# A change to a kernel

A Trainium2 kernel in raw Bass. Each change is traced through the code before it is run; then its result is given, and at the end why.

## The inputs

From the reference program:

~~~python
D_MODEL = 1024
BATCH = 1
SEQ = 1024
DEPTH = 1
MIX_WIDTH = D_MODEL
PLE_DIM = 256
DA_WIDTH = MIX_WIDTH // 2
DA_HEADS = 4
DA_V_DIM = DA_WIDTH // DA_HEADS
DA_HEAD_DIM = DA_V_DIM // 2
ROT_DIM = DA_HEAD_DIM // 4
ROPE_THETA = 500000.0
Q_BLOCK = 128
HG_WIDTH = MIX_WIDTH - DA_WIDTH
HG_HEADS = 4
HG_KEY_DIM = HG_WIDTH // HG_HEADS
HG_VAL_DIM = HG_WIDTH // HG_HEADS
CHUNK = 64
D_FF = 2816
CONV_WIDTH = 3
EPS = 1e-6
IN_SPLIT_SIZES = (
    DA_HEADS * 2 * DA_HEAD_DIM,
    DA_HEADS * 2 * DA_HEAD_DIM,
    DA_HEADS * DA_V_DIM,
    HG_HEADS * HG_KEY_DIM,
    HG_HEADS * HG_KEY_DIM,
    HG_HEADS * HG_KEY_DIM,
    HG_HEADS * HG_VAL_DIM,
    HG_HEADS * HG_VAL_DIM,
)
IN_COLS = sum(IN_SPLIT_SIZES)
IN_SPLIT_POINTS = tuple(int(c) for c in np.cumsum(IN_SPLIT_SIZES)[:-1])
HEAD_DIM = 64
CONV_HEADS = 4
ATTN_HEADS = 8
SGU_HEADS = 4
CONV_W = CONV_HEADS * HEAD_DIM
ATTN_W = ATTN_HEADS * HEAD_DIM
SGU_W = SGU_HEADS * HEAD_DIM
D_MIX = CONV_W + ATTN_W + SGU_W
def setup_inputs(seed=0):
    out = dict(first_inputs(seed))
    for name, value in second_inputs(seed + 1).items():
        if name != "x":
            out[name + "_2"] = value
    return out
def setup_inputs(seed=0):
    import zlib
    import numpy as np
    out = dict(_drawn_inputs(seed))
    spreads = {}
    factors = {'lam_q1': 64.0,
     'hg_lb_gamma': 3.104,
     'ffn_conv_b': 5.149,
     'norm_ple_g': 6.537,
     'q_norm_g_2': 5.144,
     'k_norm_g_2': 7.132,
     'sgu_norm_g_2': 6.376,
     'sgu_b_2': 4.696,
     'norm3_g_2': 36.358}
    for name, (base, spread) in spreads.items():
        noise = np.random.default_rng([zlib.crc32(name.encode()), seed]).standard_normal(out[name].shape)
        drawn = base * np.exp(spread * noise) if base else spread * noise
        out[name] = jnp.asarray(drawn.astype(out[name].dtype))
    for name, factor in factors.items():
        out[name] = (out[name] * factor).astype(out[name].dtype)
    return out
~~~

## The kernel

This version passes the check below. Parts that the changes do not touch are left out, as marked.

~~~python
import itertools
from contextlib import ExitStack
import numpy as np
import concourse.bass as bass
from concourse import mybir
F32 = mybir.dt.float32
F32R = mybir.dt.float32r
I32 = mybir.dt.int32
ALU = mybir.AluOpType
ACT = mybir.ActivationFunctionType
AX_X = mybir.AxisListType.X
P = 128
T = 1024
HALF = 512
KT = 8
# ... lines 16 to 75 left out
B_OF = ("T4", "T1", "T3", "B11", "T2", "B21", "B22")
# ... lines 77 to 91 left out
class Plan:
    def __init__(self, turn, n_pairs, depths, prior, orders):
        self.turn, self.n_pairs = turn, n_pairs
        m0 = [sum(depths[:g]) for g in range(len(depths))]
        self.groups = [list(range(m, m + d)) for m, d in zip(m0, depths)]
# ... lines 97 to 108 left out
        self.index = {kind: n for n, kind in enumerate(self.kinds)}
        self.depth_of = {m: jj for ms in self.groups for jj, m in enumerate(ms)}
        self.group_of = {m: g for g, ms in enumerate(self.groups) for m in ms}
        self.slot = [[o for first, o in orders if n >= first][-1][n % 4] for n in range(self.entries)]
        self.before = [max([m for m in range(n) if self.slot[m] == self.slot[n]], default=None)
                       for n in range(self.entries)]
# ... lines 115 to 120 left out
        for g, ms in enumerate(self.groups):
# ... lines 122 to 152 left out
        for ms in self.groups:
            for jj, m in enumerate(ms):
# ... lines 155 to 190 left out
SEGS = [seg for j in range(KT) for seg in
# ... lines 192 to 200 left out
def da_slots(h):
# ... lines 202 to 204 left out
    return [[steps.pop(0) for _ in range(n)] for n in (1, 1, 0) + (1, 2, 1) * (KT - 1) + (1, 1, 0)]
# ... lines 206 to 212 left out
def hg_slots(h):
    steps = filling(*hg_fill(h), 1)[0]
    counts = (5, 6, 3, 3, 2, 3, 2, 4, 2, 1, 2, 1, 2, 3, 2, 2, 2, 3)
    slots = [[steps.pop(0) for _ in range(n)] for n in counts]
    return slots
def out_fill():
    steps = filling(U_OUT, KT, 1, HEADS, 0, 51)[0]
    counts = (2, 5, 4, 3, 3, 3, 3, 3, 3, 3, 3, 3, 2, 3, 2, 2, 2, 2)
    return [[steps.pop(0) for _ in range(n)] for n in counts]
# ... lines 222 to 227 left out
def sb_slots(p):
# ... lines 229 to 233 left out
    return [[steps.pop(0) for _ in range(m)] for m in counts]
S_SUM = 13
def bass_two_blocks(nc, io):
    ctx = ExitStack()
    with ctx:
        def at(name, cols, off, dt=F32, parts=P):
            shape = [parts, *cols] if isinstance(cols, tuple) else [parts, cols]
            return nc.alloc_sbuf_tensor_at(name, shape, dt, offset=SBUF_BASE + off)
        def sem(name):
            return ctx.enter_context(nc.semaphore(name))
        KB = 1024
# ... lines 245 to 263 left out
        VEC_END = CST + 928 + (4 * NVEC + 31) // 32 * 32
        der = at("der", NDER, VEC_END)
        SM_END = VEC_END + (4 * NDER + 31) // 32 * 32
        rows = at("rows", (2, 16), SM_END)
        dsum = at("dsum", (2, 2, KT), SM_END + 128)
        rsm = at("rsm", P, SM_END + 256)
        guard = at("guard", P, SM_END + 256 + 512)
        one = cst[:, 0:1]
        invf = cst[:, 4:5]
        lower_rows, upper_rows = cst[:, 72:104], cst[:, 56:88]
        heads = (cst[:, 24:56], cst[:, 8:40])
        S0 = 64 * KB
        spread = at("spread", T, -15 * KB)
        spread_g = at("spread_g", T, (64 + 48) * KB)
        xpart = [at(f"part{k}", T, (16 + 4 * k if k < 4 else 32 + 4 * k) * KB) for k in range(KT)]
        ma_hi = [at(f"ma_hi{k}", T, o * KB, F32R) for k, o in enumerate((-15, -11, -7, 64))]
        ma_lo = [at(f"ma_lo{k}", T, (128 + 4 * k) * KB, F32R) for k in range(HEADS)]
        mg_hi = [at(f"mg_hi{k}", T, S0 + o * KB, F32R) for k, o in enumerate((8, 12, 36, 52))]
        mg_lo = [at(f"mg_lo{k}", T, S0 + o * KB, F32R) for k, o in enumerate((4, 32, 48, 24))]
        dq = [at("dq_even", (2, T), S0), at("dq_odd", (2, T), 144 * KB)]
        dqs = [[at(f"dqs{m}_even", T, (152 + 4 * m) * KB, F32R) for m in range(2)],
# ... lines 285 to 292 stand in the diff
        de1 = at("de1", T, S0 + 24 * KB)
        dwt = at("dwt", (2, HALF), S0 + 32 * KB)
        cosm = at("cosm", T, S0 + 40 * KB)
        sinm = at("sinm", T, S0 + 44 * KB)
        ang = at("ang", T, S0 + 49 * KB)
        ang2 = at("ang2", 64, S0 + 53 * KB)
        ang0 = at("ang0", 64, S0 + 53 * KB + 256)
        angt = at("angt", 64, S0 + 53 * KB + 512)
        third_hi = at("third_hi", T, S0 + 24 * KB, F32R)
        third_lo = at("third_lo", T, S0 + 32 * KB, F32R)
        other_q = dvt[:, :, :].rearrange("p c e -> p (c e)")
        posi = at("posi", 64, S0 + 57 * KB, mybir.dt.int32)
        turn_ = [at("turn_sin", 64, S0 + 58 * KB), at("turn_cos", 64, S0 + 58 * KB + 256),
                 at("turn_neg", 64, S0 + 58 * KB + 512)]
        hq = [at("hq_even", T, S0), at("hq_odd", T, TMP)]
        hz = [[at("hzf_even", T, S0 + 4 * KB), at("hzb_even", T, S0 + 8 * KB)],
              [at("hzf_odd", T, TMP + 4 * KB), at("hzb_odd", T, TMP + 8256 + 4096)]]
        hv = at("hv", T, S0 + 12 * KB)
        hg = at("hg", T, S0 + 16 * KB)
        hvt = at("hvt", (KT, P), S0 + 20 * KB)
        hk = at("hk", (2, T), S0 + 24 * KB)
# ... lines 314 to 350 left out
        p_raw = [at(f"p_raw{k}", T, S0 + o * KB) for k, o in enumerate((32, 56))]
        e_hi = at("e_hi", (PT, T), S0 + 40 * KB, F32R)
        e_lo_ = [at(f"e_lo_{k}", T, S0 + o * KB, F32R) for k, o in enumerate((32, 56))]
# ... lines 354 to 358 left out
        class Operands:
            def __init__(self, name, places, squares, ring_at, stage_at, raw_at, sum_at):
                self.comb = [[at(f"{name}_comb{n}{j}", (4, HALF), pl[n] * KB, F32R) for n in range(2)]
                             for j, pl in enumerate(places)]
                self.stage = [at(f"{name}_stage{j}", (4, HALF), pl[1] * KB) for j, pl in enumerate(places)]
                self.lower = [[at(f"{name}_lower{n}{j}", T, pl[2 + n] * KB, F32R) for n in range(2)]
                              for j, pl in enumerate(places)]
                self.first = [[at(f"{name}_first{n}{j}", HALF, pl[4 + n] * KB, F32R) for n in range(2)]
                              for j, pl in enumerate(places)]
                self.square = [at(f"{name}_square{t}", T, squares[t] * KB) for t in range(2)]
                self.ring = [[at(f"{name}_ring{n}{r}", (3, HALF), o[n] * KB, F32R) for n in range(2)]
                             for r, o in enumerate(ring_at)]
                self.wait_ = [at(f"{name}_wait{r}", (3, HALF), o * KB) for r, o in enumerate(stage_at)]
                self.raw = [quarter] + [[at(f"{name}_raw{jj}{i}", HALF, o * KB)[:, :] for i, o in enumerate(os)]
                                        for jj, os in enumerate(raw_at)]
                self.sums = [asum, chunk] + [at(f"{name}_sum{jj}", HALF, o * KB) for jj, o in enumerate(sum_at)]
# ... lines 375 to 410 left out
        pieces = (slice(0, HALF), slice(HALF, HALF + HALF // 2), slice(HALF + HALF // 2, T))
        def ring(tile, r):
            return tile[:, r // 2, r % 2 * HALF:(r % 2 + 1) * HALF]
        ps = ctx.enter_context(nc.psum_tensor("ps", [P, 8, HALF], F32))
# ... lines 415 to 436 left out
        ss_ready = sem("ss_ready")
        ss_zero = sem("ss_zero")
        st_sum = sem("st_sum")
        st_var = sem("st_var")
        st_root = sem("st_root")
        st_inv = sem("st_inv")
        st_bc = sem("st_bc")
        fac_out = sem("fac_out")
        fac_in = sem("fac_in")
        qk_fac_out = sem("qk_fac_out")
        qk_fac_in = sem("qk_fac_in")
        guarded = sem("guarded")
        rstd_ready = sem("rstd_ready")
        dve_step = sem("dve_step")
        act_step = sem("act_step")
        x_done = sem("x_done")
        xf_ready = sem("xf_ready")
        pos_in = sem("pos_in")
        pool_step = sem("pool_step")
        ang_ready = sem("ang_ready")
        cs_ready = sem("cs_ready")
# ... lines 458 to 465 stand in the diff
        lam_exp = sem("lam_exp")
        swapped = sem("swapped")
        qk_ready = sem("qk_ready")
        v_tr = sem("v_tr")
        v_ready = sem("v_ready")
        scored = sem("scored")
        max_ready = sem("max_ready")
        exp_done = sem("exp_done")
        w_ready = sem("w_ready")
        w_tr = sem("w_tr")
        wt_ready = sem("wt_ready")
        o_mm = sem("o_mm")
        o_half = sem("o_half")
        o_out = sem("o_out")
        o_sq = sem("o_sq")
        mix_ready = sem("mix_ready")
        hmask_in = sem("hmask_in")
        sig_done = sem("sig_done")
        ksum_ready = sem("ksum_ready")
        q_first = sem("q_first")
        k_decayed = sem("k_decayed")
# ... lines 487 to 554 left out
        qk_high = sem("qk_high")
# ... lines 556 to 561 left out
        def _(sp_):
# ... lines 563 to 575 left out
            for n, order in enumerate((2, 0, 1)):
                sp_.wait_ge(cs_ready, n + 1)
                sp_.dma_start(rope[order].rearrange("f (b t) -> (f b) t", t=64), turn_[order][:, :]
                              ).then_inc(cs_out, 16)
            sp_.wait_ge(cs_clear, 3)
            sp_.wait_ge(cs_out, 48)
            for n, m, r in ((2, sinm, 0), (0, sinm, 8), (2, sinm, 64), (0, sinm, 72), (1, cosm, 0),
                            (1, cosm, 8), (1, cosm, 64), (1, cosm, 72)):
                sp_.dma_start(m[r:r + 8, :], rope[n]).then_inc(cs_in, 16)
            sp_.wait_ge(acc_free, half_no(U_DA, 1))
            for r in (0, 64):
                sp_.dma_start(ang[r:r + 8, :], dq[0][r + 8:r + 16, 1, :]).then_inc(swapped, 16)
                sp_.dma_start(ang[r + 8:r + 16, :], dq[0][r:r + 8, 1, :]).then_inc(swapped, 16)
            def swap_rows(h, i):
                t = 1 - i
                sp_.wait_ge(acc_free, half_no(U_DA + 3 * h + i, 1))
                if i:
                    sp_.wait_ge(qk_ready, 2 * h + 1)
                elif h > 1:
                    sp_.wait_ge(st_sum, N_DA + h - 1)
                else:
                    sp_.wait_ge(qk_ready, 2)
                for r in (0, 64):
                    sp_.dma_start(ang[r:r + 8, :], dq[h % 2][r + 8:r + 16, t, :]).then_inc(swap_dma, 16)
# ... lines 600 to 609 stand in the diff
                sp_.dma_start(factors[i], rsm[0:P:16, :]).then_inc(fac_out, 16)
                sp_.wait_ge(fac_out, 16 * (i + 1))
                sp_.wait_ge(mix_ready, i)
                if i >= HEADS:
                    sp_.wait_ge(decayed, 14 * (i - HEADS + 1))
                sp_.dma_start((spread_g if i >= HEADS else spread)[:, :], factors[i].rearrange("(o c) t -> o (c t)", o=1).to_broadcast([P, T])
                              ).then_inc(fac_in, 16)
            for u in range(5, 7):
                load_mix(u)
            for h in range(1, HEADS):
                swap_rows(h, 0)
                load_mix(U_DA + 3 * h + 4)
                if h > 1:
                    spread_factors(N_DA + h - 2)
                swap_rows(h, 1)
                load_mix(U_DA + 3 * h + 5)
                pad_queries(h)
                load_mix(U_DA + 3 * h + 6)
            spread_factors(N_DA + HEADS - 2)
            def weights(name, u0, n, cols=(T, T), first=0, skip=0):
                src = io[name]
# ... lines 631 to 736 left out
            def feed_forward_weights(ff, of, first, second, p_name, emb_name, u0):
# ... lines 738 to 763 left out
                for g, ms in enumerate(ff.groups):
# ... lines 765 to 784 left out
                        src = qk_factors[p - 1, :, 2 * t + hh, :].rearrange("(o r) c -> o r c", o=1)
                        sp_.dma_start(spread_qk[64 * hh:64 * hh + 64, t, :].rearrange("p (r c) -> p r c", r=4),
                                      src.to_broadcast([64, 4, T // 4])).then_inc(qk_fac_in, 16)
            for u in range(U_SB, U_OUT2):
                p, t = divmod(u - U_SB, 3)
                if t == 2 and 2 <= p <= HEADS:
                    spread_qk_factors(p - 1)
                sp_.wait_ge(w_split, u - 1)
                sp_.dma_start(w_raw[:, u % 2, :], io["w_mix2"][u - U_SB]).then_inc(w_in[u % 2], 16)
            weights("w_out2", U_OUT2, KT)
            feed_forward_weights(FF2, of2, "w_f1", "w_f2", "p2", "w_ple2", U_PLE2)
            weights("w_ple2", U_PLE2, KT, first=1, skip=NE)
            sp_.wait_ge(x_done, 2 * KT + 2)
            sp_.dma_start(io["out"][:, KT - 1, pieces[2]], x[:, KT - 1, pieces[2]]).then_inc(out_done, 16)
            sp_.wait_ge(out_done, 16 * (KT + 2))
        @block.gpsimd
        def _(pool):
            pool.memset(der[:, DER["zero"]:DER["zero"] + 1], 0.0).then_inc(der_ready, 1)
            pool.wait_ge(der_ready, 1)
            zero = der[:, DER["zero"]:DER["zero"] + 1]
            pool.memset(sinm[:, :], 0.0).then_inc(cs_clear, 1)
# ... lines 806 to 813 stand in the diff
                        if calm:
                            pool.wait_ge(w_ready, calm[0])
                        pool.wait_ge(w_in[s], 16 * (turn + 1))
                        pool.wait_ge(acc_full, half_no(u - 2, 1))
                        nc.gpsimd.tensor_tensor(w_hi[:, s, 0:cols[s]], w_raw[:, s, 0:cols[s]],
                                                zero.to_broadcast([P, cols[s]]), ALU.add).then_inc(w_hi_done, 1)
                    pool.wait_ge(w_hi_done, u + 1)
                    if calm:
                        pool.wait_ge(w_ready, calm[1])
                    nc.gpsimd.tensor_tensor(w_lo[:, s, 0:cols[s]], w_raw[:, s, 0:cols[s]],
                                            w_hi[:, s, 0:cols[s]].bitcast(F32), ALU.subtract).then_inc(w_split, 1)
                if u0 == 0:
                    for u in range(n, U_HG + 5):
                        one_unit(u, u % 2, u // 2, False, da_calm(u) if u > 5 else None)
                else:
                    with pool.Fori(0, n // 2, 1) as i:
                        for s in range(2):
                            one_unit(u0 + 2 * i + s, s, u0 // 2 + i, False)
            def split_ahead(u):
                s = u % 2
                pool.wait_ge(w_in[s], 16 * (u // 2 + 1))
# ... lines 835 to 948 left out
            def step(ins):
                ins.then_inc(pool_step, 1)
                pool_steps[0] += 1
                pool.wait_ge(pool_step, pool_steps[0])
            def table(n, off):
# ... lines 954 to 960 left out
                for source, part in zip((a, dst, dst), TURN):
# ... lines 962 to 965 left out
            def first_low(u, hi, lo):
                pool.wait_ge(w_hi_done, u + 1)
                nc.gpsimd.tensor_tensor(lo, w_raw[:, u % 2, :], hi.bitcast(F32), ALU.subtract).then_inc(w_split, 1)
# ... lines 969 to 990 left out
        def _(pe):
            mm = nc.tensor.matmul
            def k_step(u, hf, k, s, hi, lo, nk, bank=None, free=None, at_=None):
# ... lines 994 to 1001 left out
                cols = slice(hf * HALF, hf * HALF + HALF)
                wh, wl = w_hi[:, s, k * P:(k + 1) * P], w_lo[:, s, k * P:(k + 1) * P]
                mm(ps[:, bank, :], wh, hi[:, k, cols], start=(n == 0), stop=False)
                mm(ps[:, bank, :], wh, lo[:, k, cols], start=False, stop=False)
                last = mm(ps[:, bank, :], wl, hi[:, k, cols], start=False, stop=(n == nk - 1))
# ... lines 1007 to 1009 left out
            def gemm_half(u, hf, s, hi, lo, nk, wait_k=None, first=0, end=None):
                for k in range(first, nk if end is None else end):
                    if wait_k:
                        wait_k(k)
                    k_step(u, hf, k, s, hi, lo, nk)
# ... lines 1015 to 1017 left out
            def fill_out(slot):
                for u, hf, k in slot:
# ... lines 1020 to 1029 left out
                    cols = slice(hf * HALF, hf * HALF + HALF)
                    wh, wl = w_hi[:, u % 2, k * P:(k + 1) * P], w_lo[:, u % 2, k * P:(k + 1) * P]
                    mm(out, wh, ma_hi[k][:, cols], start=(k == 0), stop=False)
                    mm(out, wh, ma_lo[k][:, cols], start=False, stop=False)
                    last = mm(out, wl, ma_hi[k][:, cols], start=False, stop=(k == HEADS - 1))
                    if k == HEADS - 1:
                        last.then_inc(acc_full, 1)
            def gated_half(u, hf, k):
# ... lines 1038 to 1042 left out
                cols = slice(hf * HALF, hf * HALF + HALF)
                wh, wl = w_hi[:, u % 2, k * P:(k + 1) * P], w_lo[:, u % 2, k * P:(k + 1) * P]
                mm(ps[:, bank, :], wh, mg_hi[k][:, cols], start=(k == 0), stop=False)
                mm(ps[:, bank, :], wh, mg_lo[k][:, cols], start=False, stop=False)
                last = mm(ps[:, bank, :], wl, mg_hi[k][:, cols], start=False, stop=(k == HEADS - 1))
                if k == HEADS - 1:
                    last.then_inc(acc_full, 1)
            def gemm(u, s, hi, lo, nk, wait_k=None):
                gemm_half(u, 0, s, hi, lo, nk, wait_k)
                gemm_half(u, 1, s, hi, lo, nk)
            def gemm_loop(u0, n, hi, lo, nk, wait_k=None, first=0):
                with pe.Fori(first, n // 2, 1) as i:
                    for s in range(2):
                        gemm(u0 + 2 * i + s, s, hi, lo, nk, wait_k if s == 0 else None)
            def head_sums(bank=7):
                for g, src in enumerate((c_buf, ss)):
                    for r in range(4):
                        last = mm(ps[32 * r:32 * r + 32, bank, 0:256], heads[g], src[:, 256 * r:256 * r + 256],
                                  start=g == 0, stop=g == 1, skip_group_check=True)
                last.then_inc(st_sum, 1)
            def head_bcast(n):
                pe.wait_ge(st_inv, n + 1)
                for g, bank in enumerate((4, 2)):
                    for r in (0, 2, 1, 3):
                        rows_ = slice(64 * (r // 2), 64 * (r // 2) + 64)
                        for hh in range(2):
                            at_ = 32 * r + 16 * g + 8 * hh
                            last = mm(ps[64 * hh:64 * hh + 64, bank + r // 2, 256 * (r % 2):256 * (r % 2) + 256],
                                      ident[rows_, at_:at_ + 1].to_broadcast([64, 64]), hsm[rows_, :],
                                      start=True, stop=True)
                last.then_inc(st_bc, 1)
            def row_sums(*sources, first=0, more=False):
                for n, src in enumerate(sources):
                    ends = n + 1 == len(sources)
                    for half, ones in enumerate((lower_rows, upper_rows)):
                        for r in range(4):
                            c = 2 * r + half
                            last = mm(ps[32 * r:32 * r + 32, 7, first:first + P], ones, src[:, c * P:(c + 1) * P],
                                      start=half == 0 and n == 0, stop=half == 1 and ends and not more,
                                      skip_group_check=True)
                if more:
                    for r in range(4):
                        last = mm(ps[32 * r:32 * r + 32, 7, first:first + P], guard[:, 32 * r:32 * r + 32],
# ... lines 1086 to 1091 left out
            def row_bcast(n, bank, src=rsm):
                pe.wait_ge(st_inv, n + 1)
                for c in (0, 4, 1, 5, 2, 6, 3, 7):
                    rows_ = slice(64 * (c // 4), 64 * (c // 4) + 64)
                    last = mm(ps[:, bank + c // 4, (c % 4) * P:(c % 4 + 1) * P],
                              ident[rows_, 16 * c:16 * c + 1].to_broadcast([64, P]), src[rows_, :],
# ... lines 1098 to 1104 left out
            def product_step(ff, of, q, i, j, bank, start, stop, done):
                r = ff.place(ff.entry(q, i))
                w = slice(j * P, (j + 1) * P)
                wh, wl = ring(w_hi, r)[:, w], ring(w_lo, r)[:, w]
                hi, lo = of.block(B_OF[i], j, 0), of.block(B_OF[i], j, 1)
                mm(ps[:, bank, :], wh, hi, start=start, stop=False, skip_group_check=True)
                mm(ps[:, bank, :], wh, lo, start=False, stop=False, skip_group_check=True)
                last = mm(ps[:, bank, :], wl, hi, start=False, stop=stop, skip_group_check=True)
# ... lines 1113 to 1131 left out
            def downward(ff, of, g, at_):
# ... lines 1133 to 1141 left out
                for jj, m in enumerate(ms):
# ... lines 1143 to 1145 left out
                    hi, lo = (of.ring[n % 3][t][:, jj, :] for t in range(2))
                    for c in range(4):
# ... lines 1148 to 1150 left out
                        w = slice(c * P, (c + 1) * P)
                        wh, wl = ring(w_hi, r)[:, w], ring(w_lo, r)[:, w]
                        ends = jj == len(ms) - 1
                        mm(out, wh, hi, start=(jj == 0 and at_ in (0, 1, 4, 5)), stop=False, skip_group_check=True)
                        mm(out, wh, lo, start=False, stop=False, skip_group_check=True)
                        last = mm(out, wl, hi, start=False, stop=(ends and at_ not in (0, 1, 4)),
# ... lines 1157 to 1159 left out
            def embed(ff, v):
                n = ff.pair0 + ff.n_pairs - 1
                for h in range(2):
                    r = ff.place(ff.emb_entry(v, h))
                    pe.wait_ge(e_lo, ff.emb_entry(v, h) + 1)
                    for t in range(2):
                        for hf in range(2):
# ... lines 1167 to 1175 left out
                            c = slice(hf * HALF, (hf + 1) * HALF)
                            out = ps[:, ff.emb_bank(e), :]
                            w = [slice((PT * t + k) * P, (PT * t + k + 1) * P) for k in range(PT)]
                            for k in range(PT):
                                if e == 0:
                                    pe.wait_ge(p_hi, 2 * ff.turn + k + 1)
                                mm(out, ring(w_lo, r)[:, w[k]], e_hi[:, k, c], start=(k == 0), stop=False)
                                mm(out, ring(w_hi, r)[:, w[k]], e_hi[:, k, c], start=False, stop=False)
                            for k in range(PT):
                                if e == 0:
                                    pe.wait_ge(p_lo, 2 * ff.turn + k + 1)
                                last = mm(out, ring(w_hi, r)[:, w[k]], e_lo_[k][:, c], start=False,
# ... lines 1188 to 1228 left out
            def first_steps(u, k, free=None):
                def pair(hf, i):
                    t = slice(hf * HALF, (hf + 1) * HALF)
                    w = slice(k * P, (k + 1) * P)
                    mm(ps[:, 2 * u + hf, :], (w_hi, w_hi, w_lo)[i][:, u, w], (a_hi, a_lo, a_hi)[i][:, k, t],
# ... lines 1234 to 1244 left out
            def third_step(hf, k):
                cols, w = slice(hf * HALF, hf * HALF + HALF), slice(k * P, (k + 1) * P)
                out = ps[:, (4, 7)[hf], :]
                mm(out, third_hi[:, w], a_hi[:, k, cols], start=(k == 0), stop=False)
                mm(out, third_hi[:, w], a_lo[:, k, cols], start=False, stop=False)
                last = mm(out, third_lo[:, w], a_hi[:, k, cols], start=False, stop=(k == KT - 1))
# ... lines 1251 to 1262 left out
                else:
                    second_step(k - 1)
            pe.wait_ge(param_in, 32)
            pe.wait_ge(ss_ready, KT)
            row_sums(ss)
            second_step(KT - 1)
            pe.wait_ge(w_split, U_DA + 3)
            for k in range(2):
                third_step(0, k)
            row_bcast(N_MIX, 5)
            for hf in range(2):
                for k in range(0 if hf else 2, KT):
                    third_step(hf, k)
            pe.wait_ge(lam_ready, 1)
            pe.wait_ge(rstd_ready, 1)
            mm(ps[:, 5, 0:2], one[0:64, :].to_broadcast([64, P]), der[0:64, DER["lamp"]:DER["lamp"] + 2],
               start=True, stop=True).then_inc(lam_mm, 1)
            def scores(h, qt, m):
                g = KT * h + qt
                t = slice(qt * P, (qt + 1) * P)
                if g:
                    pe.wait_ge(exp_done, 2 * (g - 1) + m + 1)
                for hf in range(2):
# ... lines 1286 to 1294 stand in the diff
                if g or r:
                    pe.wait_ge(wt_ready, 2 * g + r)
                for c in range(4):
                    last = nc.tensor.transpose(ps[:, 6, c * P:(c + 1) * P],
                                               de0[:, g % 2, (4 * r + c) * P:(4 * r + c + 1) * P],
                                               ident[:, :])
                last.then_inc(w_tr, 1)
            def weigh(h, qt, r):
                g = KT * h + qt
                if qt == 4 and r == 0:
                    pe.wait_ge(o_out, 2 * h + 1)
                pe.wait_ge(wt_ready, 2 * g + r + 1)
                for c in range(4):
                    last = mm(ps[:, 7, (qt % 4) * P:(qt % 4 + 1) * P], dvt[:, 4 * r + c, :],
                              dwt[:, r, c * P:(c + 1) * P], start=(r == 0 and c == 0), stop=(r == 1 and c == 3))
                last.then_inc(o_mm if r else o_half, 1)
            def values_turned(h):
                pe.wait_ge(acc_free, half_no(U_DA + 3 * h + 2, 1))
                pe.wait_ge(exp_done, 2 * KT * h)
                transposes(dv, 4, v_tr)
            for hf in range(2):
                for k in range(KT):
                    k_step(U_DA + 3, hf, k, 1, a_hi, a_lo, KT, hf, half_no(U_DA, 1))
            pe.wait_ge(lam_exp, 1)
            values_turned(0)
# ... lines 1320 to 1326 stand in the diff
                    scores(h, qt, 0)
                    fill(slots[3 * qt])
                    if qt == 0:
                        if h:
                            values_turned(h)
                        fill(slots[1])
                        pe.wait_ge(v_ready, h + 1)
                        scores(h, 0, 1)
                        if h:
                            da_sums(h - 1)
                        fill(slots[2])
                        continue
                    scores(h, qt, 1)
                    turn_weights(h, qt - 1, 0)
                    if qt > 1:
                        weigh(h, qt - 2, 1)
                    fill(slots[3 * qt + 1])
                    turn_weights(h, qt - 1, 1)
                    weigh(h, qt - 1, 0)
                    fill(slots[3 * qt + 2])
                turn_weights(h, KT - 1, 0)
# ... lines 1348 to 1354 left out
            for h in range(HEADS):
# ... lines 1356 to 1369 left out
                for c in range(KT):
                    last = mm(ps[:, 4 + c // 4, (c % 4) * P:(c % 4 + 1) * P], hatt[:, c * P:(c + 1) * P],
# ... lines 1372 to 1376 left out
                for l in range(LEVELS):
                    for g in range(2):
# ... lines 1379 to 1384 left out
                        for c in range(4 * g, 4 * g + 4):
                            for b in range(0, P, size):
                                last = mm(ps[b:b + size, (4, 2)[l % 2] + g, (c % 4) * P + b:(c % 4) * P + b + size],
# ... lines 1388 to 1392 left out
                for d in range(2):
# ... lines 1394 to 1403 left out
                    for c in range(KT):
                        last = mm(ps[:, 4 + c // 4, (c % 4) * P:(c % 4 + 1) * P], hkd[:, c, :],
# ... lines 1406 to 1412 left out
                for c in range(KT):
                    t = slice(c * P, (c + 1) * P)
# ... lines 1415 to 1419 left out
                    for n, (lhs, rhs) in enumerate(parts):
                        last = mm(ps[:, 6 + c // 4, (c % 4) * P:(c % 4 + 1) * P], lhs, rhs,
# ... lines 1422 to 1442 left out
            def embedding(n, q0, h0, u0, turn):
                if not turn:
                    pe.wait_ge(e_out, KT + 6)
                for at_, k in enumerate(KFIN):
# ... lines 1447 to 1498 left out
            def logits(p, n):
                j, k0, w, _ = SEGS[n]
                s = NSEG * p + n
                for hh in range(2):
                    if s >= 2:
                        pe.wait_ge(sa_done, 2 * (s - 2) + hh + 1)
                    r = slice(64 * hh, 64 * hh + 64)
                    mm(ps[:, 2 + 2 * (s % 2) + hh, 0:w], sk[p % 2][r, 0, j * P:(j + 1) * P],
# ... lines 1507 to 1516 left out
            def values(p, n):
# ... lines 1518 to 1522 left out
                for b in range(w // P):
                    for hh in range(2):
                        r = slice(64 * hh, 64 * hh + 64)
                        last = mm(ps[r, 7, (j % 4) * P:(j % 4 + 1) * P], svt[:, k0 // P + b, r],
# ... lines 1527 to 1586 left out
            def gate_mix(j):
# ... lines 1588 to 1590 left out
                for hh in range(2):
                    for c in range(KT):
                        last = mm(ps[:, 4 + 2 * hh + c // 4, (c % 4) * P:(c % 4 + 1) * P], gvt[:, j, c, :],
# ... lines 1594 to 1637 left out
        def _(dve):
# ... lines 1639 to 1642 left out
            def step(ins):
                ins.then_inc(dve_step, 1)
                steps[0] += 1
                dve.wait_ge(dve_step, steps[0])
# ... lines 1647 to 1726 left out
                    tt(ss[:, :], sq[:, 0, 0:T], sq[:, 1, 0:T], ALU.add).then_inc(ss_ready, 2)
                else:
                    dve.wait_ge(ss_ready, k)
                    tt(ss[:, :], ss[:, :], sq[:, k % 2, 0:T], ALU.add).then_inc(ss_ready, 1)
            dve.wait_ge(vec_in, 16)
            first_low(0)
            dve.wait_ge(w_hi_done, 1)
            tt(w_lo[:, 0, :], w_raw[:, 0, :], w_hi[:, 0, :].bitcast(F32), ALU.subtract).then_inc(w_split, 1)
            first_low(1)
            first_low(2)
            angles()
            first_sum(1)
            for k in range(3, KT):
                first_low(k)
                first_sum(k - 1)
            first_sum(KT - 1)
            row_inverse(N_MIX, 1.0 / T)
            products()
            dve.wait_ge(rstd_ready, 1)
            leave(U_DA, dq[0][:, 1, :])
            leave(U_DA + 1, dq[0][:, 0, :], 0, 2)
# ... lines 1748 to 1754 stand in the diff
                ts(rows[:, m, 1:2], rows[:, m, 0:1], -0.125, None, ALU.mult).then_inc(max_ready, 1)
            def combine(h, qt):
                g = KT * h + qt
                r = g % 2
                dve.wait_ge(exp_done, 2 * g + 2)
                step(nc.vector.reciprocal(rows[:, r, 5:6], dsum[:, h % 2, 1, qt:qt + 1]))
                step(stt(rows[:, r, 6:7], rows[:, r, 5:6], dcol("neg_lam"), dsum[:, h % 2, 0, qt:qt + 1],
                         ALU.mult, ALU.mult))
                stt(de0[:, r, :], de1[:, :], rows[:, r, 6:7], de0[:, r, :], ALU.mult,
                    ALU.add).then_inc(w_ready, 1)
            def turn_first(t):
                dve.wait_ge(acc_free, half_no(U_DA + 1 - t, 1))
                tt(de0[0:80, t, :], dq[0][0:80, t, :], cosm[0:80, :], ALU.mult).then_inc(dve_step, 1)
                steps[0] += 1
            def rotate_first(t):
                other = ang[0:80, :] if t else other_q[0:80, :]
                dve.wait_ge(swapped if t else swap_dma, 64)
                step(tt(other, other, sinm[0:80, :], ALU.mult))
                tt(dq[0][0:80, t, :], de0[0:80, t, :], other, ALU.add).then_inc(qk_ready, 1)
                dve.wait_ge(qk_ready, 2 - t)
            def rotate(h, t, part):
                qk, other = dq[h % 2][0:80, t, :], ang[0:80, :]
                if part == 0:
                    dve.wait_ge(swap_dma, 64 * (2 * h + 1 - t))
                    step(tt(other, other, sinm[0:80, :], ALU.mult))
                elif part == 1:
                    step(tt(qk, qk, cosm[0:80, :], ALU.mult))
                else:
                    tt(qk, qk, other, ALU.add).then_inc(qk_ready, 1)
# ... lines 1784 to 1792 stand in the diff
                dve.wait_ge(fac_in, 16 * (h + 1))
                stt(mix[:, h, :], mix[:, h, :], dcol("subln"), spread[:, :], ALU.mult,
                    ALU.mult).then_inc(mix_ready, 1)
            turn_first(1)
            turn_first(0)
            leave_half(U_DA + 2, 0, dv[:, :], 4)
            dve.wait_ge(dve_step, steps[0])
            rotate_first(1)
            rotate_first(0)
            for t in (1, 0):
                for m in range(2):
                    low(0, t, m)
            leave_half(U_DA + 2, 1, dv[:, :], 7)
            bounds()
            leave(U_DA + 3, dq[1][:, 1, :])
            for h in range(HEADS):
                u_next = da_fill(h)[0]
                slots = da_slots(h)
                if h + 1 < HEADS:
                    next_ = [dq[(h + 1) % 2][:, 0, :], dv[:, :], dq[h % 2][:, 1, :] if h + 2 < HEADS else hq[0][:, :]]
                else:
# ... lines 1814 to 1858 left out
            def mix_low(k, lo, hi):
                dve.wait_ge(f_hi, F_MIX + k + 1)
                tt(lo[:, :], mix[:, k, :], hi[:, :].bitcast(F32), ALU.subtract).then_inc(f_lo, 1)
            def add_part(slot):
                for u, hf in finished(slot, HEADS):
                    k, c = u - U_OUT, slice(hf * HALF, (hf + 1) * HALF)
# ... lines 1865 to 1871 left out
            for h in range(HEADS):
# ... lines 1873 to 1894 left out
                for d in range(2):
# ... lines 1896 to 1901 left out
                    ins = tt(hqd[:, 1 - d, :], hqh[:, :], hf_[:, d, :], ALU.mult)
                ins.then_inc(q_first, 1)
# ... lines 1904 to 1970 left out
                for d in range(2):
# ... lines 1972 to 1976 left out
                    for a, c in zip(order[:-1], order[1:]):
                        kv = ps[:, 4 + a // 4, (a % 4) * P:(a % 4 + 1) * P]
                        dst = hk[:, d, c * P:(c + 1) * P]
                        if a == order[0]:
                            ins = nc.vector.tensor_copy(dst, kv)
                        else:
                            ins = stt(dst, hk[:, d, a * P:(a + 1) * P],
                                      far[:, first + KT * d + a:first + KT * d + a + 1], kv, ALU.mult, ALU.add)
                        if c == order[-1]:
                            ins.then_inc(state_ready, 1)
                        else:
                            step(ins)
# ... lines 1989 to 2003 left out
            def add_to_x(u, k, old=None, bank=0):
                for hf in range(2):
                    c = slice(hf * HALF, (hf + 1) * HALF)
# ... lines 2007 to 2112 left out
            def block_low(ff, of, n):
                g = n // 7
                if g < len(ff.groups):
                    d = len(ff.groups[g])
                    hi, lo = of.ring[n % 3]
                    dve.wait_ge(block_hi, ff.block0 + n + 1)
                    tt(lo[:, 0:d, :], of.wait_[n % 2][:, 0:d, :], hi[:, 0:d, :].bitcast(F32),
# ... lines 2120 to 2125 left out
            def downs(ff, of, h, gain):
# ... lines 2127 to 2134 left out
                for g in range(len(ff.groups)):
                    for at_ in range(7):
                        if g + 1 == len(ff.groups) and at_ == 6:
                            for j in range(2):
                                r = slice(2 * j, 2 * j + 2)
# ... lines 2140 to 2142 left out
                            for j in range(2):
                                r = slice(2 * j, 2 * j + 2)
# ... lines 2145 to 2200 left out
            def gated_tile(q):
# ... lines 2202 to 2219 left out
                ins = tt(uv[:, 1, :], upper if q else uv[:, 1, :], rstd[:, HALF:T], ALU.mult)
                if q:
                    step(ins)
                else:
                    ins.then_inc(gated, 1)
# ... lines 2225 to 2227 left out
                if q in (2, 4, 6, 8):
                    differences(slice(q // 2 - 1, q // 2))
# ... lines 2230 to 2251 left out
            def embedding(u0, turn, rs):
# ... lines 2253 to 2257 left out
                for k in range(KT - 1 if turn else KT):
# ... lines 2259 to 2266 left out
                    for hf in range(2):
                        c = slice(hf * HALF, (hf + 1) * HALF)
                        dve.wait_ge(pg_sig, 2 * (KT * turn + k) + hf + 1)
                        ins = tt(c_buf[:, c], emb[k][:, c], pad_a[:, 0, c], ALU.mult)
                        if hf == 0:
                            ins.then_inc(dve_step, 1)
                            steps[0] += 1
                        else:
                            step(ins)
# ... lines 2276 to 2323 left out
            def remains(p, n, hh):
                _, _, w, masked = SEGS[n]
# ... lines 2326 to 2335 left out
            def weights(p, n, hh):
                _, _, w, masked = SEGS[n]
# ... lines 2338 to 2353 left out
            for t, gain in enumerate((dcol("qn"), col("kn"))):
# ... lines 2355 to 2357 left out
            for p in range(HEADS):
# ... lines 2359 to 2364 left out
                for n in range(NSEG + 1):
# ... lines 2366 to 2375 left out
                    if p + 1 < HEADS and n == NSEG - 1:
                        dve.wait_ge(qk_fac_in, 64 * (p + 1))
                        for t, gain in enumerate((dcol("qn"), col("kn"))):
# ... lines 2379 to 2389 left out
            def gate_bias(j):
                dve.wait_ge(gs_mm, j + 1)
                for hh in range(2):
                    r = slice(64 * hh, 64 * hh + 64)
# ... lines 2394 to 2454 left out
            for q in range(FF2.n_pairs):
                if q in (2, 3):
                    differences(slice(2 * q - 4, 2 * q - 2))
# ... lines 2458 to 2465 left out
        def _(act):
            def av(out, in_, f, **kw):
                return nc.scalar.activation(out, in_, f, **kw)
            steps = [0]
            def step(ins):
                ins.then_inc(act_step, 1)
                steps[0] += 1
                act.wait_ge(act_step, steps[0])
# ... lines 2474 to 2543 left out
            for r in (0, 64):
                act.dma_start(other_q[r:r + 8, :], dq[0][r + 8:r + 16, 0, :]).then_inc(swap_dma, 16)
                act.dma_start(other_q[r + 8:r + 16, :], dq[0][r:r + 8, 0, :]).then_inc(swap_dma, 16)
# ... lines 2547 to 2561 left out
                av(dwt[:, r, :], ps[:, 6, :], ACT.Copy).then_inc(wt_ready, 1)
                if r == 0 and qt == 4:
                    output_half(h, 0)
            def output_half(h, hf):
                act.wait_ge(o_mm, KT * h + 4 * hf + 4)
                av(mix[:, h, hf * HALF:(hf + 1) * HALF], ps[:, 7, :], ACT.Copy).then_inc(o_out, 1)
            def high_q(h, m):
                act.wait_ge(qk_ready, 2 * h + 2)
                r = slice(64 * m, 64 * m + 64)
                av(dqs[h % 2][m][r, :], dq[h % 2][r, 0, :], ACT.Copy).then_inc(qk_high, 1)
            def high_k(h, m):
                act.wait_ge(qk_ready, 2 * h + 1)
                r, o = slice(64 * m, 64 * m + 64), slice(64 * (1 - m), 64 * (1 - m) + 64)
                if h:
                    av(dkk[h % 2][m][o, :], dq[h % 2][r, 1, :], ACT.Copy)
                av(dkk[h % 2][m][r, :], dq[h % 2][r, 1, :], ACT.Copy).then_inc(qk_high, 1)
            def value_rows(h):
                act.wait_ge(v_tr, h + 1)
                if h:
                    act.wait_ge(o_mm, KT * h)
                av(dvt[:, :, :], banks(4).rearrange("p (c e) -> p c e", c=KT), ACT.Copy).then_inc(v_ready, 1)
            for m in range(2):
# ... lines 2584 to 2597 stand in the diff
                    if qt == 1:
                        turned(h, 0, 0)
                    for m in range(2):
                        exps(h, qt, m)
                        if qt > 1 or qt and m:
                            turned(h, qt - 1, m)
                    if qt == 1 and h:
                        row_sqrt(N_DA + h - 1)
                    if qt in (3, 4) and h + 1 < HEADS:
                        high_k(h + 1, qt - 3)
                    elif qt in (5, 6) and h + 1 < HEADS:
                        high_q(h + 1, qt - 5)
                turned(h, KT - 1, 0)
                turned(h, KT - 1, 1)
                if h + 1 < HEADS:
                    act.wait_ge(qk_ready, 2 * h + 4)
                output_half(h, 1)
                act.wait_ge(o_out, 2 * h + 2)
                if h:
                    act.wait_ge(st_sum, N_DA + h)
                av(ang[:, :], mix[:, h, :], ACT.Square).then_inc(o_sq, 1)
            act.dma_start(hmask[:, :, :], io["hmask"]).then_inc(hmask_in, 16)
            def mix_high(k, hi):
                act.wait_ge(mix_ready, max(k + 1, HEADS))
                av(hi[:, :], mix[:, k, :], ACT.Copy).then_inc(f_hi, 1)
# ... lines 2623 to 2705 left out
            def combined_high(of, which, jj):
# ... lines 2707 to 2710 left out
                for n, name in enumerate(("T1", "T2", "T3", "T4")):
# ... lines 2712 to 2790 left out
            def feed_forward(ff, of, n_stat, first_part, second_part):
# ... lines 2792 to 2833 left out
                for g, ms in enumerate(ff.groups):
                    for at_, i in enumerate(DORD):
# ... lines 2836 to 2907 left out
            def embedding(u0, turn, n):
                row_sqrt(n)
                keep_rstd(n, 2 if turn else 5)
                for k in range(KT - 1 if turn else KT):
                    for hf in range(2):
                        c = slice(hf * HALF, (hf + 1) * HALF)
# ... lines 2914 to 2961 left out
            def out_rows(p, n):
                j, _, _, masked = SEGS[n]
                if j % 4 == 3 and (j < 4 or not masked):
                    act.wait_ge(so_mm, 2 * (NSEG * p + n) + 2)
                    c = slice(j // 4 * HALF, (j // 4 + 1) * HALF)
# ... lines 2967 to 3053 left out
            for n, c in enumerate(pieces):
# ... lines 3055 to 3083 left out
def kernel(**inputs):
# ... lines 3085 to 3114 left out
    for j, name in enumerate(("lam_q1", "lam_k1", "lam_q2", "lam_k2")):
# ... lines 3116 to 3151 left out
~~~

## The check

Each version is built for the chip and then run in the instruction-level simulator with its race detector on. The run must end, and the outputs must be finite and agree with the reference within bounds. A version can fail by a data race, a semaphore race, a deadlock, NaN or inf, wrong values, a read of memory that it has not written, or a refusal by the build. The simulator fills memory that was never written with NaN and refuses most reads of bytes that still belong to an earlier tile.

## Change 1, to the kernel above

~~~diff
--- before.py
+++ after.py
@@ -285,8 +285,11 @@
                [at(f"dqs{m}_odd", T, TMP + 8256 + 4096 * m, F32R) for m in range(2)]]
         dkk = [[at(f"dkk{m}_even", T, S0 + (53 + 4 * m) * KB, F32R) for m in range(2)],
                [at(f"dkk{m}_odd", T, TMP + 4096 * m, F32R) for m in range(2)]]
-        dkl = [at("dkl_even", T, S0 + 4 * KB, F32R), at("dkl_odd", T, 148 * KB, F32R)]
-        dqz = [at("dqz0", T, S0 + 28 * KB, F32R), at("dqz1", T, S0 + 36 * KB, F32R)]
+        dkl = [[at(f"dkl{m}_{n}", HALF, o[m], F32R) for m in range(2)]
+               for n, o in (("even", (S0 + 36 * KB, S0 + 6 * KB)), ("odd", (S0 + 38 * KB, 150 * KB)))]
+        dqc = at("dqc", T, S0 + 28 * KB, F32R)
+        def map_rows(m):
+            return slice(64 * m, 64 * m + 64), slice(64 * (1 - m), 64 * (1 - m) + 64)
         dv = at("dv", T, S0 + 8 * KB)
         dvt = at("dvt", (KT, P), S0 + 12 * KB)
         de0 = at("de0", (2, T), S0 + 16 * KB)
@@ -458,8 +461,7 @@
         cs_clear = sem("cs_clear")
         cs_out = sem("cs_out")
         cs_in = sem("cs_in")
-        z_clear = sem("z_clear")
-        z_in = sem("z_in")
+        copied_in = sem("copied_in")
         swap_dma = sem("swap_dma")
         der_ready = sem("der_ready")
         lam_mm = sem("lam_mm")
@@ -600,10 +602,10 @@
                     sp_.dma_start(ang[r + 8:r + 16, :], dq[h % 2][r:r + 8, t, :]).then_inc(swap_dma, 16)
             def pad_queries(h):
                 sp_.wait_ge(qk_high, 4 * h + 4)
-                sp_.wait_ge(scored, 2 * KT * h)
+                sp_.wait_ge(scored, 4 * KT * h)
                 for m in range(2):
-                    r = slice(64 * m, 64 * m + 64)
-                    sp_.dma_start(dqz[m][r, :].bitcast(F32), dqs[h % 2][m][r, :].bitcast(F32)).then_inc(z_in, 16)
+                    r, o = map_rows(m)
+                    sp_.dma_start(dqc[o, :].bitcast(F32), dqs[h % 2][m][r, :].bitcast(F32)).then_inc(copied_in, 16)
             def spread_factors(n):
                 i = SPREAD.index(n)
                 sp_.wait_ge(st_inv, n + 1)
@@ -806,8 +808,6 @@
             pool.memset(cosm[:, :], 1.0).then_inc(cs_clear, 1)
             pool.memset(ang[:, :], 0.0).then_inc(cs_clear, 1)
             pool.memset(other_q, 0.0).then_inc(cs_clear, 1)
-            for m in range(2):
-                pool.memset(dqz[m][:, :].bitcast(F32), 0.0).then_inc(z_clear, 1)
             def split(u0, n, cols=(T, T)):
                 def one_unit(u, s, turn, high_there, calm=None):
                     if not high_there:
@@ -1286,9 +1286,10 @@
                     mm(ps[:, 2 + 2 * m + hf, :], dqs[h % 2][m][:, t], dkk[h % 2][m][:, hf * HALF:(hf + 1) * HALF],
                        start=True, stop=False)
                 for hf in range(2):
-                    last = mm(ps[:, 2 + 2 * m + hf, :], dqz[m][:, t], dkl[h % 2][:, hf * HALF:(hf + 1) * HALF],
-                              start=False, stop=True)
-                last.then_inc(scored, 1)
+                    r = map_rows(hf)[0]
+                    q = dqs[h % 2][m] if hf == m else dqc
+                    last = mm(ps[:, 2 + 2 * m + hf, :], q[r, t], dkl[h % 2][m][r, :], start=False, stop=True)
+                    last.then_inc(scored, 1)
             def turn_weights(h, qt, r):
                 g = KT * h + qt
                 pe.wait_ge(w_ready, g + 1)
@@ -1320,7 +1321,7 @@
             for h in range(HEADS):
                 slots = da_slots(h)
                 pe.wait_ge(qk_low, 2 * h + 2)
-                pe.wait_ge(z_in, 32 * (h + 1))
+                pe.wait_ge(copied_in, 32 * (h + 1))
                 if h == 0:
                     pe.wait_ge(qk_ready, 2)
                 for qt in range(KT):
@@ -1748,7 +1749,7 @@
             dve.wait_ge(cs_in, 128)
             def row_max(h, qt, m):
                 g = KT * h + qt
-                dve.wait_ge(scored, 2 * g + m + 1)
+                dve.wait_ge(scored, 4 * g + 2 * m + 2)
                 step(nc.vector.reduce_max(rows[:, m, 0:1], banks(2 + 2 * m), AX_X))
                 if g:
                     dve.wait_ge(exp_done, 2 * (g - 1) + m + 1)
@@ -1784,9 +1785,16 @@
                     dve.wait_ge(qk_ready, 2 * h + 2 - t)
             def low(h, t, m):
                 dve.wait_ge(qk_high, 4 * h + 2 * (1 - t) + m + 1)
-                r, o = slice(64 * m, 64 * m + 64), slice(64 * (1 - m), 64 * (1 - m) + 64)
+                r, o = map_rows(m)
                 hi = (dkk if t else dqs)[h % 2][m][r, :].bitcast(F32)
-                ins = tt(dkl[h % 2][r, :] if t else dqs[h % 2][m][o, :], dq[h % 2][r, t, :], hi, ALU.subtract)
+                if t:
+                    for hf in range(2):
+                        c = slice(hf * HALF, (hf + 1) * HALF)
+                        ins = tt(dkl[h % 2][m][map_rows(hf)[0], :], dq[h % 2][r, 1, c], hi[:, c], ALU.subtract)
+                    if m == 0:
+                        step(ins)
+                else:
+                    ins = tt(dqs[h % 2][m][o, :], dq[h % 2][r, 0, :], hi, ALU.subtract)
                 if m:
                     ins.then_inc(qk_low, 1)
             def da_norm(h):
@@ -2584,14 +2592,13 @@
                 high_k(0, m)
             for m in range(2):
                 high_q(0, m)
-            act.wait_ge(z_clear, 2)
             for m in range(2):
                 r, o = slice(64 * m, 64 * m + 64), slice(64 * (1 - m), 64 * (1 - m) + 64)
                 act.wait_ge(qk_high, m + 1)
                 av(dkk[0][m][o, :], dkk[0][m][r, :].bitcast(F32), ACT.Copy)
             for m in range(2):
-                r = slice(64 * m, 64 * m + 64)
-                av(dqz[m][r, :], dq[0][r, 0, :], ACT.Copy).then_inc(z_in, 16)
+                r, o = map_rows(m)
+                av(dqc[o, :], dq[0][r, 0, :], ACT.Copy).then_inc(copied_in, 16)
             for h in range(HEADS):
                 value_rows(h)
                 for qt in range(KT):
~~~

### Trace

1. Diff walk.
- Buffers: `dkl` becomes four [128,512] F32R tiles: even at S0+36 KB and S0+6 KB, odd at S0+38 KB and 150 KB. `dqz0`/`dqz1` go and `dqc` [128,1024] stands at S0+28 KB. `map_rows` is new.
- Semaphores: `z_clear` and `z_in` go, `copied_in` comes.
- `pad_queries`: the `scored` count doubles and the DMAs write `dqc[o]`.
- Pool: two memsets are removed.
- `scores`: the closing matmul takes 64 rows and increments `scored` per half, in banks 2+2m+hf.
- PE head loop: it waits on `copied_in`.
- `row_max`: waits for `4 * g + 2 * m + 2`.
- `low`: the key branch is split in halves, with a `step` at m=0.
- ACT: the `z_clear` wait is dropped and `dqc` is filled.

2. Space. Each half tile is 512×4 = 2 KB. S0+36..38 and S0+38..40 lie in old `dqz1`; S0+28..32 is old `dqz0`. S0+6..8 is the second half of `dq[0][:, 1, :]`, since `dq_even` is (2,1024) fp32 over S0..S0+8. 150..152 is the same part of `dq_odd` at 144. Neighbours: `de1` ends at S0+28, `dwt` and `third_lo` fill S0+32..36, `cosm` starts at S0+40. No bytes outside the old tiles are taken, so the earlier and later users of the regions meet no larger footprint.

3. Does the product still compute the same sum? `dqs[m]` holds q-high on rows r=64m.. and q-low on rows o; `dkk[m]` holds k-high on both. The first matmul gives qhi·khi + qlo·khi. The missing term is qhi·klo. For m=0, hf=0: `q = dqs[0]`, rows 0:64, which is qhi of map 0, times `dkl[0][0:64]`, columns 0:512 of klo. For m=0, hf=1: `dqc[64:128]` times `dkl[0][64:128]`, columns 512:1024. `dqc[o, :]` for m=0 is written from rows 0:64 of the query, so it is qhi of map 0. For m=1, hf=0: `dqc[0:64]`, filled by m=1 with o=0:64, is right; hf=1 takes `dqs[1][64:128]`, also right. The old zero rows contributed nothing. The term is complete.

4. Are all those bytes written before use? `dqc` rows 64:128 come from m=0 and 0:64 from m=1, all 1024 columns. Each `dkl[m]` gets rows 0:64 (hf=0) and 64:128 (hf=1), all 512 columns. The removed memsets therefore leave no unwritten row. The sole printed `z_clear` wait is deleted with its increments; `cs_clear` keeps its own.

5. In-place hazard in `low(h,1,m)`. m=0 reads `dq[0:64,1,0:512]` and `dq[0:64,1,512:1024]` and writes away at S0+36. m=1, hf=0 reads `dq[64:128,1,0:512]` but writes rows 0:64 at S0+6, which is `dq[0:64,1,512:1024]`. Is that input still needed? Its DVE reader is the m=0, hf=1 instruction, and `if m == 0: step(ins)` waits on exactly that one; the hf=0 instruction precedes it on a FIFO engine. m=1, hf=1 writes rows 64:128 at S0+6 from the identical bytes, element onto itself, and m=1, hf=0 had read only columns 0:512 of those rows. Columns are disjoint, so no input is lost.

6. Other readers of the newly overwritten rows 0:64. ACT's `high_k(h,0)` reads `dq[0:64,1,:]`, both copies before its increment. m=1 waits `qk_high >= 4h+2`, which needs both `high_k` increments. The swap DMAs read rows 0..15 and 64..79; `rotate_first` waits `swapped` 64 and `rotate` waits `swap_dma` before rotating, long before `high_k`. For head 0 the ACT cross copies read `dkk[0]`, not `dq`. What `bounds()` reads is not printed. The printed readers are all ordered.

7. When are `dkl` tiles reused? Head 2 rewrites the even tiles during head 1, after DVE has waited in head 0's last `row_max` for `scored >= 4*7+4 = 32`, which covers all head-0 matmuls. Odd tiles follow the same course one head on. During head h, `next_` places the key of h+2 in `dq[h%2][:, 1, :]`, which overlaps `dkl[h%2][1]`. The old `dkl` filled all of that slice and was likewise read to the last score; the gating lines 1814–1858 are left out. The overlap has shrunk, and no new overlapping access arises there.

8. Counts. Each `scores` call gives 2, each g gives 4, each head 32. `row_max` at g=0: m=0 waits 2, m=1 waits 4. At g=12, m=0: 48 before it plus 2 gives 50, matching the formula. At g=31, m=1: 124+4=128, the final total. `pad_queries(h)` waits 32h: for h=1, all of head 0; for h=3, 96. Could a wait be met by a later call's increment? The Trainium skill's TensorE page says matmuls start and complete in program order, and the call for the other m comes later on the same queue. The sums identify their producers.

9. `copied_in`: ACT adds 16 twice for head 0, giving 32. Each `pad_queries(h)` adds two DMAs of 16. PE waits 32(h+1). SP issues head 1's pair only after `scored` 32, while PE's head-0 wait precedes any score, so no early satisfaction. SP's wait needs only finished scores of the previous head and `qk_high`, neither of which needs this DMA: no cycle.

10. `dqc` overwrites: old readers are head h-1's scores, all counted by 32h. The DMA source is `dqs[h%2][m][r]`; `low(h,0,m)` writes only rows o, so nothing writes the source meanwhile. PE reads `dqs` rows r in the closing matmul too, no later than the increment.

11. PSUM and row tiles. Bank 2+2m+0 receives a full-array matmul then row tile 0; bank 2+2m+1 a full one then row tile 64. The PSUM page warns that different row tiles of one tiling mode must not write one bank at the same time. Here the two tiles go to different banks, the arrangement `row_bcast` uses with `bank + c // 4`. A full-array matmul holds all rows, so a later half tile is behind it in order. M=128 with `start=True` on the first marks every output column in all quadrants, and the second adds. Operand starts 0 and 64 agree on both sides, and K=64 is used by `logits` as well. Both tiles signal separately, so `row_max` sees both banks finished.

12. Operand legality: `low` has both inputs at the same start row r, with the output in the other half in some cases, as in `dqs[...][o, :]` before. The ACT copy from r to o is of the kind of `dkk[0][m][o]`. Dtypes stay F32R in SBUF. `step` in `low` bumps `steps[0]` along with the semaphore, so later waits stay in line.

13. PE waits `qk_low >= 2h+2`, whose increments stand on the last m=1 instruction of each branch; the m=0 pieces precede it on DVE, and the last key m=0 piece is itself awaited. Nothing is read early.

14. Weighing: no fault found in the printed lines. The riskiest access is `low`'s m=1, hf=0 write over `dq[0:64,1,512:1024]`; `if m == 0: step(ins)` together with the `qk_high` wait closes it. Residual doubt lies in unprinted gating and in how row tiles mixed with full matmuls are judged. The forecast is a pass.

Verdict before the run: it passes the check (chance of passing: 84 in 100).

### Result

The version passed the check. It also gave the right result on a Trainium2 chip.

## Why change 1 passed

A near version failed with a data race:

~~~text
RaceCondition: Single-core race (core 0)
WRITE(dkl0_even_107) without proper synchronization with prior op READ(dq_even_97) which is Activation instruction #38, but this WRITE is only synchronized with Activation instructions through #37.
Prior Instruction I-24171 : ACT Activation wait:S[qk_ready]>=1 out=[dt.float32r@dkk1_even_104_set+65536:[[1024, 64], [1, 1024]]] in=[dt.float32@dq_even_97_set+132096:[[2048, 64], [1, 1024]], 0, 1, 0] func=ActivationFunctionType.Copy  update:S[qk_high]++1
[cut]
~~~

From that version to this one (the hunks that bear on the fault; 3 others are left out):

~~~diff
--- before.py
+++ after.py
@@ -286,7 +286,7 @@
         dkk = [[at(f"dkk{m}_even", T, S0 + (53 + 4 * m) * KB, F32R) for m in range(2)],
                [at(f"dkk{m}_odd", T, TMP + 4096 * m, F32R) for m in range(2)]]
-        dkl = [[at(f"dkl{m}_{n}", HALF, o + 2 * m * KB, F32R) for m in range(2)]
-               for n, o in (("even", S0 + 4 * KB), ("odd", 148 * KB))]
-        dqc = [at("dqc0", T, S0 + 28 * KB, F32R), at("dqc1", T, S0 + 36 * KB, F32R)]
+        dkl = [[at(f"dkl{m}_{n}", HALF, o[m], F32R) for m in range(2)]
+               for n, o in (("even", (S0 + 36 * KB, S0 + 6 * KB)), ("odd", (S0 + 38 * KB, 150 * KB)))]
+        dqc = at("dqc", T, S0 + 28 * KB, F32R)
         def map_rows(m):
             return slice(64 * m, 64 * m + 64), slice(64 * (1 - m), 64 * (1 - m) + 64)
@@ -2595,5 +2599,5 @@
             for m in range(2):
                 r, o = map_rows(m)
-                av(dqc[m][o, :], dq[0][r, 0, :], ACT.Copy).then_inc(copied_in, 16)
+                av(dqc[o, :], dq[0][r, 0, :], ACT.Copy).then_inc(copied_in, 16)
             for h in range(HEADS):
                 value_rows(h)
~~~

The risky place is `low`, whose key remainders are written over the key's own bytes in `dq`. In this version only `dkl[h % 2][1]` lies there: S0 + 6 KB is columns 512 to 1023 of `dq[0][:, 1, :]`, and 150 KB the same part of the odd tile. Its hf=0 piece writes rows 0:64, which map 0 still supplies to `high_k(h, 0)` on ACT and to `low`'s own m=0 pieces.

Two lines close this. For m=1, `dve.wait_ge(qk_high, 4 * h + 2 * (1 - t) + m + 1)` asks for 4h+2, so both maps' `high_k` copies are done. `if m == 0:` / `step(ins)` makes DVE wait for its own last m=0 read.

The near version put `dkl0_even` at S0 + 4 KB, over columns 0 to 511. Its m=0 pieces wait only for 4h+1, while its hf=1 piece writes rows o = 64:128. The message shows that: the WRITE of `dkl0_even_107` against ACT's READ of `dq_even_97`, out `dkk1_even_104`, the map-1 copy, ordered only through the ACT instruction before it. Moving m=0's tile to S0 + 36 KB, which needed the single `dqc`, removes that overlap.

The trace in hindsight. The forecast was right. Steps 5 and 6 decided it: step 5 by the bytes at S0+6 and the `step` at m=0, step 6 by `qk_high >= 4h+2`, which covers both maps' copies. Step 6's "both copies before its increment" holds for h above 0; for head 0 there is one copy. Step 2 rightly puts m=0's tile in old `dqz1`, away from `dq`, the very point on which the near version failed. The counts recompute: 32 for head 0, 50 at g=12, 128 at the end. Step 7 leaned on left-out lines for the next key's arrival, and step 6 left `bounds()` open; the passing run reported no race in either. The doubt in step 14 over mixed row tiles is settled for this kernel by the simulator and by the chip run.

To carry over. When a remainder tile lies over its own source and its rows no longer match the rows read, check each piece's wait against every engine still reading those bytes, including reads for the other map, and the same engine's earlier pieces.
